# Weight-split subtraction and the schedule of the background modulation work over the six stages

A Trainium2 kernel in Tile, reviewed for correctness before it was run.

## The reference

~~~python
import math
import jax, jax.numpy as jnp
from jax import lax
import numpy as np
D_MODEL = 1024
BATCH = 1
SEQ = 256
DEPTH = 2
N_MIXERS = 2
N_HEADS = 8
HEAD_DIM = D_MODEL // N_HEADS
DIFF_HALF = HEAD_DIM // 2
MOBA_BLOCK = 256
MOBA_TOPK = 3
Q_BLOCK = 128
D_FF = -(-8 * D_MODEL // (3 * 256)) * 256
N_BUCKETS = 32
MAX_EXACT = N_BUCKETS // 2
MAX_DISTANCE = 2048
N_MOBA_LAYERS = (DEPTH + 1) // 2
N_DIFF_LAYERS = DEPTH // 2
RMS_EPS = 1e-6
NEG_INF = -1e30
def rms_norm(x, g):
    x32 = x.astype(jnp.float32)
    y = x32 * lax.rsqrt(jnp.mean(x32 * x32, axis=-1, keepdims=True) + RMS_EPS)
    return (y * g.astype(jnp.float32)).astype(x.dtype)
def t5_bucket(rel):
    n = jnp.maximum(rel, 0)
    nf = jnp.maximum(n, 1).astype(jnp.float32)
    large = MAX_EXACT + (jnp.log(nf / MAX_EXACT) / math.log(MAX_DISTANCE / MAX_EXACT)
                         * (N_BUCKETS - MAX_EXACT)).astype(jnp.int32)
    large = jnp.minimum(large, N_BUCKETS - 1)
    return jnp.where(n < MAX_EXACT, n, large)
def moba_attention(h, w_qkv, w_o, rel_table):
    B, S, _ = h.shape
    pad = (-S) % MOBA_BLOCK
    s_pad = S + pad
    nb = s_pad // MOBA_BLOCK
    nq = s_pad // Q_BLOCK
    k_sel_n = min(MOBA_TOPK, nb)
    q, k, v = jnp.split(h @ w_qkv, 3, axis=-1)
    def heads(t):
        t = t.reshape(B, S, N_HEADS, HEAD_DIM).transpose(0, 2, 1, 3)
        return jnp.pad(t, ((0, 0), (0, 0), (0, pad), (0, 0)))
    q = heads(q) * (HEAD_DIM ** -0.5)
    k, v = heads(k), heads(v)
    k_blk = k.reshape(B, N_HEADS, nb, MOBA_BLOCK, HEAD_DIM)
    v_blk = v.reshape(B, N_HEADS, nb, MOBA_BLOCK, HEAD_DIM)
    k_mean = jnp.mean(k_blk, axis=3)
    q_blocks = q.reshape(B, N_HEADS, nq, Q_BLOCK, HEAD_DIM).transpose(2, 0, 1, 3, 4)
    b_idx = jnp.arange(B)[:, None, None, None]
    h_idx = jnp.arange(N_HEADS)[None, :, None, None]
    table_t = rel_table.T
    def one_block(args):
        qb, qi = args
        q_pos = qi * Q_BLOCK + jnp.arange(Q_BLOCK)
        own = qi // (MOBA_BLOCK // Q_BLOCK)
        gate = jnp.einsum('bhqd,bhnd->bhqn', qb, k_mean).astype(jnp.float32)
        gate = jnp.where(jnp.arange(nb) < own, gate, NEG_INF)
        _, sel = lax.top_k(gate, k_sel_n)
        slot_valid = jnp.repeat(jnp.arange(k_sel_n) < own, MOBA_BLOCK)
        k_sel = k_blk[b_idx, h_idx, sel].reshape(B, N_HEADS, Q_BLOCK, k_sel_n * MOBA_BLOCK, HEAD_DIM)
        v_sel = v_blk[b_idx, h_idx, sel].reshape(B, N_HEADS, Q_BLOCK, k_sel_n * MOBA_BLOCK, HEAD_DIM)
        k_pos_sel = (sel[..., None] * MOBA_BLOCK + jnp.arange(MOBA_BLOCK)).reshape(
            B, N_HEADS, Q_BLOCK, k_sel_n * MOBA_BLOCK)
        bias_sel = table_t[h_idx, t5_bucket(q_pos[None, None, :, None] - k_pos_sel)]
        s_sel = jnp.einsum('bhqd,bhqkd->bhqk', qb, k_sel).astype(jnp.float32) + bias_sel.astype(jnp.float32)
        s_sel = jnp.where(slot_valid, s_sel, NEG_INF)
        k_own = lax.dynamic_slice_in_dim(k, own * MOBA_BLOCK, MOBA_BLOCK, axis=2)
        v_own = lax.dynamic_slice_in_dim(v, own * MOBA_BLOCK, MOBA_BLOCK, axis=2)
        k_pos_own = own * MOBA_BLOCK + jnp.arange(MOBA_BLOCK)
        rel_own = q_pos[:, None] - k_pos_own[None, :]
        bias_own = jnp.moveaxis(rel_table[t5_bucket(rel_own)], -1, 0)
        s_own = jnp.einsum('bhqd,bhkd->bhqk', qb, k_own).astype(jnp.float32) + bias_own[None].astype(jnp.float32)
        s_own = jnp.where(rel_own >= 0, s_own, NEG_INF)
        p = jax.nn.softmax(jnp.concatenate([s_sel, s_own], axis=-1), axis=-1).astype(v.dtype)
        n_sel = k_sel_n * MOBA_BLOCK
        return (jnp.einsum('bhqk,bhqkd->bhqd', p[..., :n_sel], v_sel)
                + jnp.einsum('bhqk,bhkd->bhqd', p[..., n_sel:], v_own))
    o = lax.map(one_block, (q_blocks, jnp.arange(nq)))
    o = o.transpose(1, 0, 3, 2, 4).reshape(B, s_pad, D_MODEL)[:, :S]
    return o @ w_o
def diff_attention(h, w_qkv, w_o, lam, subln_g, rel_table, layer_idx):
    B, S, _ = h.shape
    nq = S // Q_BLOCK
    lambda_init = 0.8 - 0.6 * math.exp(-0.3 * layer_idx)
    q, k, v = jnp.split(h @ w_qkv, 3, axis=-1)
    q = q.reshape(B, S, N_HEADS, 2, DIFF_HALF).transpose(0, 2, 3, 1, 4) * (DIFF_HALF ** -0.5)
    k = k.reshape(B, S, N_HEADS, 2, DIFF_HALF).transpose(0, 2, 3, 1, 4)
    v = v.reshape(B, S, N_HEADS, HEAD_DIM).transpose(0, 2, 1, 3)
    lam32 = lam.astype(jnp.float32)
    lam_full = (jnp.exp(jnp.sum(lam32[0] * lam32[1])) - jnp.exp(jnp.sum(lam32[2] * lam32[3]))
                + lambda_init)
    q_blocks = q.reshape(B, N_HEADS, 2, nq, Q_BLOCK, DIFF_HALF).transpose(3, 0, 1, 2, 4, 5)
    k_pos = jnp.arange(S)
    def one_block(args):
        qb, qi = args
        q_pos = qi * Q_BLOCK + jnp.arange(Q_BLOCK)
        rel = q_pos[:, None] - k_pos[None, :]
        bias = jnp.moveaxis(rel_table[t5_bucket(rel)], -1, 0)
        s = jnp.einsum('bhcqd,bhckd->bhcqk', qb, k).astype(jnp.float32) + bias[None, :, None].astype(jnp.float32)
        s = jnp.where(rel >= 0, s, NEG_INF)
        p = jax.nn.softmax(s, axis=-1)
        a = p[:, :, 0] - lam_full * p[:, :, 1]
        return jnp.einsum('bhqk,bhkd->bhqd', a.astype(v.dtype), v)
    o = lax.map(one_block, (q_blocks, jnp.arange(nq)))
    o = o.transpose(1, 2, 0, 3, 4).reshape(B, N_HEADS, S, HEAD_DIM)
    o = rms_norm(o, subln_g) * (1.0 - lambda_init)
    o = o.transpose(0, 2, 1, 3).reshape(B, S, D_MODEL)
    return o @ w_o
def swiglu(h, w_in, w_out):
    g, u = jnp.split(h @ w_in, 2, axis=-1)
    return (jax.nn.silu(g) * u) @ w_out
def first_inputs(seed: int = 0) -> dict:
    key = jax.random.key(seed)
    ks = jax.random.split(key, 16)
    f32 = jnp.float32
    D = D_MODEL
    return {
        "x": jax.random.normal(ks[0], (BATCH, SEQ, D), f32),
        "c": jax.random.normal(ks[1], (BATCH, D), f32),
        "rel_bias": 0.5 * jax.random.normal(ks[2], (N_BUCKETS, N_HEADS), f32),
        "ada_w": jax.random.normal(ks[3], (DEPTH, D, 6 * D), f32) * D ** -0.5,
        "ada_b": 0.01 * jax.random.normal(ks[4], (DEPTH, 6 * D), f32),
        "norm_g": 1.0 + 0.1 * jax.random.normal(ks[5], (DEPTH, 4, D), f32),
        "moba_w_qkv": jax.random.normal(ks[6], (N_MOBA_LAYERS, D, 3 * D), f32) * D ** -0.5,
        "moba_w_o": jax.random.normal(ks[7], (N_MOBA_LAYERS, D, D), f32) * D ** -0.5,
        "diff_w_qkv": jax.random.normal(ks[8], (N_DIFF_LAYERS, D, 3 * D), f32) * D ** -0.5,
        "diff_w_o": jax.random.normal(ks[9], (N_DIFF_LAYERS, D, D), f32) * D ** -0.5,
        "diff_lambda": 0.1 * jax.random.normal(ks[10], (N_DIFF_LAYERS, 4, DIFF_HALF), f32),
        "diff_subln_g": 1.0 + 0.1 * jax.random.normal(ks[11], (N_DIFF_LAYERS, HEAD_DIM), f32),
        "ffn_w_in": jax.random.normal(ks[12], (DEPTH, D, 2 * D_FF), f32) * D ** -0.5,
        "ffn_w_out": jax.random.normal(ks[13], (DEPTH, D_FF, D), f32) * D_FF ** -0.5,
    }
def first_block(x, c, rel_bias, ada_w, ada_b, norm_g, moba_w_qkv, moba_w_o, diff_w_qkv, diff_w_o,
              diff_lambda, diff_subln_g, ffn_w_in, ffn_w_out):
    c_act = jax.nn.silu(c)
    for i in range(DEPTH):
        mod = (c_act @ ada_w[i] + ada_b[i])[:, None, :]
        sh_a, sc_a, g_a, sh_f, sc_f, g_f = jnp.split(mod, 6, axis=-1)
        h = rms_norm(x, norm_g[i, 0]) * (1.0 + sc_a) + sh_a
        if i % N_MIXERS == 0:
            y = moba_attention(h, moba_w_qkv[i // 2], moba_w_o[i // 2], rel_bias)
        else:
            y = diff_attention(h, diff_w_qkv[i // 2], diff_w_o[i // 2], diff_lambda[i // 2],
                               diff_subln_g[i // 2], rel_bias, i)
        x = x + g_a * rms_norm(y, norm_g[i, 1])
        h = rms_norm(x, norm_g[i, 2]) * (1.0 + sc_f) + sh_f
        x = x + g_f * rms_norm(swiglu(h, ffn_w_in[i], ffn_w_out[i]), norm_g[i, 3])
    return x
DEPTH_2 = 1
N_MIXERS_2 = 3
CONF_CONV_WIDTH = 31
POOL_WINDOWS = (2, 4, 8, 16)
POOL_GROUPS = len(POOL_WINDOWS)
POOL_GROUP_DIM = D_MODEL // POOL_GROUPS
SHORT_CONV_WIDTH = 3
FFN_CONV_WIDTH = 3
D_FF_2 = 2816
LN_EPS = 1e-5
N_A = (DEPTH_2 + N_MIXERS_2 - 1) // N_MIXERS_2
N_B = (DEPTH_2 + N_MIXERS_2 - 2) // N_MIXERS_2
N_C = (DEPTH_2 + N_MIXERS_2 - 3) // N_MIXERS_2
def rmsnorm(x, g):
    x32 = x.astype(jnp.float32)
    y = x32 * lax.rsqrt(jnp.mean(x32 * x32, axis=-1, keepdims=True) + RMS_EPS)
    return y.astype(x.dtype) * g
def layernorm(x, g, b):
    x32 = x.astype(jnp.float32)
    mu = jnp.mean(x32, axis=-1, keepdims=True)
    var = jnp.mean(jnp.square(x32 - mu), axis=-1, keepdims=True)
    y = (x32 - mu) * lax.rsqrt(var + LN_EPS)
    return y.astype(x.dtype) * g + b
def causal_dwconv(x, w):
    k, ch = w.shape
    return lax.conv_general_dilated(
        x, w[:, None, :].astype(x.dtype), window_strides=(1,), padding=[(k - 1, 0)],
        dimension_numbers=("NWC", "WIO", "NWC"), feature_group_count=ch)
def conformer_conv_module(h, w1, b1, dw_w, dw_b, ln_g, ln_b, w2, b2):
    u = h @ w1 + b1
    a, gt = jnp.split(u, 2, axis=-1)
    u = a * jax.nn.sigmoid(gt)
    u = causal_dwconv(u, dw_w) + dw_b
    u = jax.nn.silu(layernorm(u, ln_g, ln_b))
    return u @ w2 + b2
def pooling_mixer(h, group_w, group_b, ch_scale):
    bsz, t_len, d = h.shape
    h32 = h.astype(jnp.float32)
    cs = jnp.cumsum(h32, axis=1)
    pos = jnp.arange(1, t_len + 1, dtype=jnp.float32)[None, :, None]
    means = []
    for g, w in enumerate(POOL_WINDOWS):
        csg = cs[..., g * POOL_GROUP_DIM:(g + 1) * POOL_GROUP_DIM]
        prev = jnp.pad(csg, ((0, 0), (w, 0), (0, 0)))[:, :t_len]
        means.append((csg - prev) / jnp.minimum(pos, float(w)))
    pooled = (jnp.concatenate(means, axis=-1) - h32).astype(h.dtype)
    pooled = pooled.reshape(bsz, t_len, POOL_GROUPS, POOL_GROUP_DIM)
    mixed = jnp.einsum("btgc,gcd->btgd", pooled, group_w).reshape(bsz, t_len, d)
    return (mixed + group_b) * ch_scale
def short_conv_mixer(h, w_in, w_conv, w_out):
    bcx = h @ w_in
    gb, gc, v = jnp.split(bcx, 3, axis=-1)
    return (gb * causal_dwconv(gc * v, w_conv)) @ w_out
def conv_ffn(h, w_up, dw_w, dw_b, w_down):
    u = causal_dwconv(h @ w_up, dw_w) + dw_b
    gt, v = jnp.split(u, 2, axis=-1)
    return (jax.nn.silu(gt) * v) @ w_down
def second_inputs(seed: int = 0) -> dict:
    key = jax.random.key(seed)
    ks = iter(jax.random.split(key, 40))
    d, f = D_MODEL, D_FF_2
    def nrm(shape, scale):
        return scale * jax.random.normal(next(ks), shape, jnp.float32)
    def gain(shape):
        return 1.0 + nrm(shape, 0.05)
    return {
        "x": nrm((BATCH, SEQ, d), 1.0),
        "c": nrm((BATCH, d), 1.0),
        "mod_w": nrm((DEPTH_2, d, 6 * d), 0.5 * d ** -0.5),
        "mod_b": nrm((DEPTH_2, 6 * d), 0.02),
        "norm_pre_mix": gain((DEPTH_2, d)),
        "norm_post_mix": gain((DEPTH_2, d)),
        "norm_pre_ffn": gain((DEPTH_2, d)),
        "norm_post_ffn": gain((DEPTH_2, d)),
        "a_pw1_w": nrm((N_A, d, 2 * d), d ** -0.5),
        "a_pw1_b": nrm((N_A, 2 * d), 0.02),
        "a_dw_w": nrm((N_A, CONF_CONV_WIDTH, d), CONF_CONV_WIDTH ** -0.5),
        "a_dw_b": nrm((N_A, d), 0.02),
        "a_ln_g": gain((N_A, d)),
        "a_ln_b": nrm((N_A, d), 0.02),
        "a_pw2_w": nrm((N_A, d, d), d ** -0.5),
        "a_pw2_b": nrm((N_A, d), 0.02),
        "b_group_w": nrm((N_B, POOL_GROUPS, POOL_GROUP_DIM, POOL_GROUP_DIM), POOL_GROUP_DIM ** -0.5),
        "b_group_b": nrm((N_B, d), 0.02),
        "b_scale": gain((N_B, d)),
        "c_in_w": nrm((N_C, d, 3 * d), d ** -0.5),
        "c_conv_w": nrm((N_C, SHORT_CONV_WIDTH, d), SHORT_CONV_WIDTH ** -0.5),
        "c_out_w": nrm((N_C, d, d), d ** -0.5),
        "f_up_w": nrm((DEPTH_2, d, 2 * f), d ** -0.5),
        "f_dw_w": nrm((DEPTH_2, FFN_CONV_WIDTH, 2 * f), FFN_CONV_WIDTH ** -0.5),
        "f_dw_b": nrm((DEPTH_2, 2 * f), 0.02),
        "f_down_w": nrm((DEPTH_2, f, d), f ** -0.5),
    }
def second_block(x, c, mod_w, mod_b, norm_pre_mix, norm_post_mix, norm_pre_ffn, norm_post_ffn,
              a_pw1_w, a_pw1_b, a_dw_w, a_dw_b, a_ln_g, a_ln_b, a_pw2_w, a_pw2_b,
              b_group_w, b_group_b, b_scale,
              c_in_w, c_conv_w, c_out_w,
              f_up_w, f_dw_w, f_dw_b, f_down_w):
    c_act = jax.nn.silu(c)
    for i in range(DEPTH_2):
        mod = c_act @ mod_w[i] + mod_b[i]
        sh_m, sc_m, gt_m, sh_f, sc_f, gt_f = [m[:, None, :] for m in jnp.split(mod, 6, axis=-1)]
        h = rmsnorm(x, norm_pre_mix[i]) * (1.0 + sc_m) + sh_m
        kind, slot = i % N_MIXERS_2, i // N_MIXERS_2
        if kind == 0:
            y = conformer_conv_module(h, a_pw1_w[slot], a_pw1_b[slot], a_dw_w[slot], a_dw_b[slot],
                                      a_ln_g[slot], a_ln_b[slot], a_pw2_w[slot], a_pw2_b[slot])
        elif kind == 1:
            y = pooling_mixer(h, b_group_w[slot], b_group_b[slot], b_scale[slot])
        else:
            y = short_conv_mixer(h, c_in_w[slot], c_conv_w[slot], c_out_w[slot])
        x = x + gt_m * rmsnorm(y, norm_post_mix[i])
        h = rmsnorm(x, norm_pre_ffn[i]) * (1.0 + sc_f) + sh_f
        y = conv_ffn(h, f_up_w[i], f_dw_w[i], f_dw_b[i], f_down_w[i])
        x = x + gt_f * rmsnorm(y, norm_post_ffn[i])
    return x
def setup_inputs(seed=0):
    out = dict(first_inputs(seed))
    for name, value in second_inputs(seed + 1).items():
        if name != "x":
            out[name + "_2"] = value
    return out
def reference(
    x, c, rel_bias, ada_w, ada_b, norm_g, moba_w_qkv, moba_w_o, diff_w_qkv, diff_w_o,
    diff_lambda, diff_subln_g, ffn_w_in, ffn_w_out, c_2, mod_w_2, mod_b_2, norm_pre_mix_2,
    norm_post_mix_2, norm_pre_ffn_2, norm_post_ffn_2, a_pw1_w_2, a_pw1_b_2, a_dw_w_2, a_dw_b_2,
    a_ln_g_2, a_ln_b_2, a_pw2_w_2, a_pw2_b_2, b_group_w_2, b_group_b_2, b_scale_2, c_in_w_2,
    c_conv_w_2, c_out_w_2, f_up_w_2, f_dw_w_2, f_dw_b_2, f_down_w_2,
):
    x = first_block(
        x, c, rel_bias, ada_w, ada_b, norm_g, moba_w_qkv, moba_w_o, diff_w_qkv, diff_w_o,
        diff_lambda, diff_subln_g, ffn_w_in, ffn_w_out,
    )
    return second_block(
        x, c_2, mod_w_2, mod_b_2, norm_pre_mix_2, norm_post_mix_2, norm_pre_ffn_2,
        norm_post_ffn_2, a_pw1_w_2, a_pw1_b_2, a_dw_w_2, a_dw_b_2, a_ln_g_2, a_ln_b_2,
        a_pw2_w_2, a_pw2_b_2, b_group_w_2, b_group_b_2, b_scale_2, c_in_w_2, c_conv_w_2,
        c_out_w_2, f_up_w_2, f_dw_w_2, f_dw_b_2, f_down_w_2,
    )
_drawn_inputs = setup_inputs
def setup_inputs(seed=0):
    import zlib
    import numpy as np
    out = dict(_drawn_inputs(seed))
    spreads = {}
    factors = {'mod_b_2': 2.814,
     'norm_pre_mix_2': 5.671,
     'norm_post_mix_2': 6.04,
     'norm_pre_ffn_2': 4.676,
     'norm_post_ffn_2': 6.213,
     'a_pw1_b_2': 8.0,
     'a_dw_b_2': 7.641,
     'a_ln_g_2': 5.156,
     'a_ln_b_2': 8.0,
     'a_pw2_b_2': 8.0,
     'f_dw_b_2': 8.0}
    for name, (base, spread) in spreads.items():
        noise = np.random.default_rng([zlib.crc32(name.encode()), seed]).standard_normal(out[name].shape)
        drawn = base * np.exp(spread * noise) if base else spread * noise
        out[name] = __import__('jax').numpy.asarray(drawn.astype(out[name].dtype))
    for name, factor in factors.items():
        out[name] = (out[name] * factor).astype(out[name].dtype)
    return out
~~~

## The kernel before

This version passed the check below.

Parts that the change does not touch are left out, as marked.

~~~python
import math
from contextlib import ExitStack
import numpy as np
import concourse.bass as bass
import concourse.tile as tile
from concourse import mybir
from concourse.masks import make_identity
from concourse._compat import with_exitstack
F32 = mybir.dt.float32
F32R = mybir.dt.float32r
AF = mybir.ActivationFunctionType
ALU = mybir.AluOpType
PSUM = bass.MemoryType.PSUM
DRAM = bass.MemoryType.DRAM
P = 128
S = 256
D = 1024
NH = 8
DH = 128
FF = 2816
NK = D // P
EPS = 1e-6
LN_EPS = 1e-5
CW = 31
N_BUCKETS = 32
MAX_DISTANCE = 2048
BIG = 1e30
DVE_TILES = 2
PE_TILES = tuple(range(DVE_TILES, D // P))
UW = S + CW
def bucket_rows():
    exact = N_BUCKETS // 2
    rel = np.maximum(255 - np.arange(384), 0)
    nf = np.maximum(rel, 1).astype(np.float32)
    large = exact + (np.log(nf / np.float32(exact)) / np.float32(math.log(MAX_DISTANCE / exact))
                     * np.float32(N_BUCKETS - exact)).astype(np.int32)
    large = np.minimum(large, N_BUCKETS - 1)
    b = np.where(rel < exact, rel, large)
    return (b[None, :] == np.arange(N_BUCKETS)[:, None]).astype(np.float32)
@with_exitstack
def net(ctx: ExitStack, tc: tile.TileContext, a, out):
    nc = tc.nc
    def pool(name, bufs, **kw):
        return ctx.enter_context(tc.tile_pool(name=name, bufs=bufs, **kw))
    one = pool("one", 1)
    rawp = pool("rawp", 4)
    hlp = pool("hlp", 8)
    coef = pool("coef", 3)
    two = pool("two", 2)
    work = pool("work", 10)
    small = pool("small", 4)
    big = pool("big", 1)
    acc = pool("acc", 4, space=PSUM)
    up = pool("up", 2, space=PSUM)
    tr = pool("tr", 2, space=PSUM)
    dram = pool("dram", 1, space=DRAM)
    newest = {}
    spare = ["v", "oh", "ol"]
    def load(parts):
        if spare:
            raw = big.tile([P, 2048], F32, name="raw0", tag=spare.pop())
        else:
            raw = rawp.tile([P, 2048], F32, name="raw")
        for dst, src in parts(raw):
            nc.sync.dma_start(dst, src)
        return raw
    def parked(*tags):
        rooms = []
        for tag in tags:
            if tag == "q":
                for _ in range(2):
                    t = two.tile([P, 1024], F32R, name="park", tag=tag)
                    rooms.append(t)
            else:
                t = big.tile([P, 2, 1024], F32R, name="park", tag=tag)
                rooms += [t[:, 0, :], t[:, 1, :]]
        return rooms
    def split(raw, blocks=False, rooms=None):
        pieces = []
        for j in range(2):
            r = raw[:, 1024 * j:1024 * j + 1024]
            if rooms:
                h, l = rooms[2 * j], rooms[2 * j + 1]
            else:
                h = hlp.tile([P, 1024], F32R, name="h")
                l = hlp.tile([P, 1024], F32R, name="l")
            if blocks:
                r = raw.rearrange("p (k n) -> p k n", k=8)[:, :, j * P:j * P + P]
                h, l = (t.rearrange("p (k n) -> p k n", k=8) for t in (h, l))
            newest["high"] = nc.scalar.activation(h, r, AF.Copy).ins
            for k in (slice(0, 4), slice(4, 8)) if blocks else (slice(0, 512), slice(512, 1024)):
                newest["split"] = nc.vector.tensor_sub(l[:, k], r[:, k], h[:, k].bitcast(F32)).ins
            pieces.append((h, l))
        return pieces
    def rows_unit(w, k0, c0, rooms=None):
        return split(load(lambda raw: [(
            raw.rearrange("p (k n) -> p k n", k=2),
            w[k0 * P:k0 * P + 256, c0:c0 + 1024].rearrange("(k p) n -> p k n", p=P))]), rooms=rooms)
    def cols_unit(w, c):
        return split(load(lambda raw: [(raw.rearrange("p (k n) -> p k n", k=8),
                                        w[:, c:c + 256].rearrange("(k p) n -> p k n", p=P))]), blocks=True)
    def half_unit(w, q, cols, rooms=None):
        def parts(raw):
            v = raw.rearrange("p (k n) -> p k n", k=4)
            return [(v[:, :, i * 256:i * 256 + 256],
                     w[512 * q:512 * q + 512, c:c + 256].rearrange("(k p) n -> p k n", p=P))
                    for i, c in enumerate(cols)]
        return [tuple(t.rearrange("p (k n) -> p k n", k=2) for t in hl) for hl in split(load(parts), rooms=rooms)]
    def mm3(ps, lh, ll, rh, rl, start, stop):
        nc.tensor.matmul(ps, lh, rh, start=start, stop=False, skip_group_check=True)
        nc.tensor.matmul(ps, lh, rl, start=False, stop=False, skip_group_check=True)
        nc.tensor.matmul(ps, ll, rh, start=False, stop=stop, skip_group_check=True)
    ident = one.tile([P, P], F32, name="ident")
    make_identity(nc, ident)
    ones32 = one.tile([P, 32], F32, name="ones32")
    nc.vector.memset(ones32, 1.0)
    mhalf = one.tile([P, 1], F32, name="mhalf")
    nc.gpsimd.memset(mhalf, -0.5)
    x = one.tile([P, 2, D], F32, name="x")
    def silu_vec(src, name, queue):
        c = one.tile([P, 8], F32, name=name + "_v")
        queue.dma_start(c, src.rearrange("(p k) -> p k", p=P))
        cs = one.tile([P, 8], F32, name=name + "_s")
        nc.scalar.activation(cs, c, AF.Silu)
        return cs
    c1 = silu_vec(a["c"][0], "c1", nc.sync)
    c2 = silu_vec(a["c_2"][0], "c2", nc.gpsimd)
    def halves(t):
        return [t[:, 0:512], t[:, 512:1024]]
    def bcast(vec):
        return bass.AP(tensor=vec.tensor, offset=vec.offset, ap=[[0, P], [1, D]])
    def bcast_coef(vec):
        t = coef.tile([P, D], F32, name="coef")
        nc.sync.dma_start(t, bcast(vec))
        return t
    scratch = dram.tile([18, D], F32, name="scratch")
    bquad = one.tile([P, 256], F32, name="bquad")
    gquad = one.tile([P, 256], F32, name="gquad")
    for t in (bquad, gquad):
        nc.gpsimd.memset(t, 0.0)
    def load_quad(vec, t, queue=nc.sync):
        queue.dma_start(t.rearrange("(g r) n -> g r n", r=32)[:, 0, :], vec.rearrange("(g n) -> g n", g=4))
        return t
    def mod_load(w, j, r, halved=False):
        src = w[:, j * D:j * D + D].rearrange("(p k) n -> p k n", k=8)[:, 2 * r:2 * r + 2, :]
        if halved:
            return load(lambda raw: [(raw[:, 1024 * kk:1024 * kk + 1024], src[:, kk, :]) for kk in range(2)])
        return load(lambda raw: [(raw.rearrange("p (k n) -> p k n", k=2), src)])
    def mod_sum(w, j, c):
        t = None
        for r in range(4):
            raw = mod_load(w, j, r)
            for kk in range(2):
                k = 2 * r + kk
                src = raw[:, 1024 * kk:1024 * kk + 1024]
                if k == 0:
                    t = one.tile([P, D], F32, name="gemv")
                with tc.issue_after(newest["split"]):
                    if k == 0:
                        nc.vector.tensor_scalar(t, src, c[:, 0:1], None, op0=ALU.mult)
                    else:
                        nc.vector.scalar_tensor_tensor(t, src, c[:, k:k + 1], t, op0=ALU.mult, op1=ALU.add)
            yield t if r == 3 else None
    def mod_finish(row, j, g, slot):
        if g is not None:
            gq = load_quad(g, gquad)
            if j % 3 == 1:
                nc.vector.scalar_tensor_tensor(row, row, 1.0, gq, op0=ALU.add, op1=ALU.mult)
            else:
                nc.vector.tensor_mul(row, row, gq)
        nc.sync.dma_start(scratch[slot].rearrange("(g n) -> g n", g=4),
                          row.rearrange("(g r) n -> g r n", r=32)[:, 0, :])
    def quads(ps, c, k, src, start, stop):
        for q in range(4):
            nc.tensor.matmul(ps[32 * q:32 * q + 32, 0:256], c[:, k:k + 1].to_broadcast([P, 32]),
                             src[:, 256 * q:256 * q + 256], start=start, stop=stop,
                             tile_position=(0, 32 * q), skip_group_check=True)
    def mod_vector(w, b, j, g, slot, c):
        bq = load_quad(b[j * D:j * D + D], bquad)
        for t in mod_sum(w, j, c):
            if t is None:
                yield
        ps = tr.tile([P, 512], F32, name="tr")
        for q in range(4):
            nc.tensor.matmul(ps[32 * q:32 * q + 32, 0:256], ones32, t[:, 256 * q:256 * q + 256],
                             start=True, stop=True, tile_position=(0, 32 * q), skip_group_check=True)
        row = work.tile([P, 256], F32, name="row", tag="w")
        nc.vector.tensor_add(row, ps[:, 0:256], bq)
        mod_finish(row, j, g, slot)
        done.add(slot)
        yield
    jobs = []
    for layer in range(3):
        if layer < 2:
            w, b, c = a["ada_w"][layer], a["ada_b"][layer], c1
            gains = [a["norm_g"][layer, i] for i in range(4)]
        else:
            w, b, c = a["mod_w_2"][0], a["mod_b_2"][0], c2
            gains = [a[n][0] for n in ("norm_pre_mix_2", "norm_post_mix_2", "norm_pre_ffn_2", "norm_post_ffn_2")]
        g_of = {0: None, 1: gains[0], 2: gains[1], 3: None, 4: gains[2], 5: gains[3]}
        for j in (1, 0, 2, 4, 3, 5):
            jobs.append((w, b, j, g_of[j], layer * 6 + j, c))
    done = set()
    def background():
        for job in jobs[2:]:
            w, b, j, g, slot, c = job
            yield from mod_vector(w, b, j, g, slot, c)
    bg = background()
    plan = {"left": 0, "slots": 0, "skip": 0}
    def bg_plan(steps, slots, skip=0):
        plan.update(left=steps, slots=slots, skip=skip)
    def bg_step():
        if plan["skip"]:
            plan["skip"] -= 1
            return
        if plan["slots"] <= 0:
            return
        n = -(-plan["left"] // plan["slots"])
        plan["slots"] -= 1
        plan["left"] -= n
        for _ in range(n):
            next(bg, None)
    def fetch(layer, j):
        slot = layer * 6 + j
        while slot not in done:
            next(bg)
        return bcast_coef(scratch[slot])
    def first_norm(T):
        bias = [bquad, gquad]
        gain = work.tile([P, 256], F32, name="gain", tag="w")
        nc.gpsimd.memset(gain, 0.0)
        for i, t in enumerate(bias):
            load_quad(jobs[i][1][jobs[i][2] * D:jobs[i][2] * D + D], t, nc.scalar)
        load_quad(jobs[0][3], gain, nc.scalar)
        sums = [acc.tile([P, 512], F32, name="acc") for _ in range(2)]
        cols = []
        for i in range(2):
            w, b, j, g, slot, c = jobs[i]
# ... lines 239 to 246 left out
            row = work.tile([P, 256], F32, name="row", tag="w")
# ... lines 248 to 250 left out
            ps = up.tile([P, 512], F32, name="up")
            for m in range(2):
                nc.tensor.transpose(ps[:, m * P:m * P + P], row[:, m * P:m * P + P], ident)
            col = small.tile([P, 4, 2], F32, name="col")
            nc.vector.tensor_copy(col, ps[:, 0:256].rearrange("p (m q r) -> p q m r", m=2, q=4)[:, :, :, 0])
            cols.append(col.rearrange("p q m -> p (q m)"))
            if i == 0:
                for h in range(2):
                    ss = small.tile([P, 2], F32, name="ss")
# ... lines 260 to 263 left out
                    for n in range(2):
                        t = two.tile([P, 512], F32, name="hn")
                        nc.vector.tensor_scalar(t, src[n], r, None, op0=ALU.mult)
                        ps = tr.tile([P, 512], F32, name="tr")
# ... lines 268 to 274 left out
        def shifted(u):
            for k in (2 * u, 2 * u + 1):
                v = nb[:, k, :]
                with ExitStack() as order:
                    if u:
                        order.enter_context(tc.issue_after(newest["high"]))
                    nc.scalar.activation(T[0][:, k, :], v, AF.Identity, bias=cols[1][:, k:k + 1])
                nc.vector.scalar_tensor_tensor(T[1][:, k, :], v, cols[1][:, k:k + 1], T[0][:, k, :].bitcast(F32),
                                               op0=ALU.add, op1=ALU.subtract)
        return shifted
    nb = big.tile([P, NH, S], F32, name="nb")
    def bias_tiles():
        st = hlp.tile([P, 1024], F32, name="stage", tag="h")
# ... lines 288 to 291 left out
        ps = tr.tile([P, 512], F32, name="tr")
# ... lines 293 to 295 left out
        d = dram.tile([NH, 384], F32, name="biasrows")
        nc.gpsimd.dma_start(d, u)
        tps = []
        for i in range(2):
            tp = hlp.tile([P, 1024], F32, name="toep", tag="l")
# ... lines 301 to 305 left out
        for i, tp in enumerate(tps):
            for j in range(2):
                ps = tr.tile([P, 512], F32, name="tr")
# ... lines 309 to 313 left out
    nlam = one.tile([P, 1], F32, name="nlam")
    def lam_col():
        v = a["diff_lambda"][0]
        t = work.tile([P, 4, 64], F32, name="lamv", tag="w")
        nc.gpsimd.dma_start(t, bass.AP(tensor=v.tensor, offset=v.offset, ap=[[0, P], [64, 4], [1, 64]]))
        e = small.tile([P, 2], F32, name="lame")
        j = work.tile([P, 64], F32, name="lamj", tag="w")
# ... lines 321 to 323 left out
        ex = small.tile([P, 2], F32, name="lamx")
        nc.scalar.activation(ex, e, AF.Exp)
        df = small.tile([P, 1], F32, name="lamd")
        nc.vector.tensor_sub(df, ex[:, 1:2], ex[:, 0:1])
        nc.vector.tensor_scalar(nlam, df, -lam_init, None, op0=ALU.add)
    vcol = one.tile([P, 41], F32, name="vcol")
    fcol = one.tile([P, 4, 44], F32, name="fcol")
    dcol = one.tile([P, DVE_TILES, CW], F32, name="dcol")
    def columns():
        r1 = two.tile([41, P], F32, name="rowsa", tag="kk")
# ... lines 334 to 338 left out
        ps = tr.tile([P, 512], F32, name="tr")
# ... lines 340 to 342 left out
        for i in range(4):
            rf = two.tile([44, P], F32, name="rowsf", tag="kk")
            v = a["f_dw_b_2"][0] if i == 3 else a["f_dw_w_2"][0, i]
            nc.sync.dma_start(rf, v.rearrange("(k p) -> k p", p=P))
            ps = tr.tile([P, 512], F32, name="tr")
            nc.tensor.transpose(ps[:, :44], rf, ident[:44, :44])
            nc.vector.tensor_copy(fcol[:, i, :], ps[:, :44])
        rd = two.tile([CW, DVE_TILES * P], F32, name="rowsd", tag="kk")
        nc.sync.dma_start(rd, a["a_dw_w_2"][0, :, 0:DVE_TILES * P])
        ps = tr.tile([P, 512], F32, name="tr")
# ... lines 353 to 355 left out
    sel = one.tile([P, 32], F32, name="sel")
    taps = one.tile([P, 8, 32], F32, name="taps")
    conv_lhs = {}
    def conv_taps():
        w = a["a_dw_w_2"][0]
        for j in range(4):
            rows = slice(32 * j, 32 * j + 32)
            nc.vector.tensor_copy(sel[rows, :], ident[rows, rows])
        for i in range(2):
            r = work.tile([P, 4, 32], F32, name="tapr", tag="w")
# ... lines 366 to 372 left out
            ps = tr.tile([P, 512], F32, name="tr")
            nc.tensor.transpose(ps[:, 0:P], r.rearrange("p j c -> p (j c)"), ident)
            nc.vector.tensor_copy(taps[:, 4 * i:4 * i + 4, :].rearrange("p m t -> p (m t)"), ps[:, 0:P])
    def conv_weights(ts):
        for t in ts:
            i = PE_TILES.index(t)
            if i < 4:
                if i % 2 == 0:
                    base = big.tile([P, 2, 8, 4, 32], F32, name="dwl", tag=("oh", "ol")[i // 2])
                d = base[:, i % 2]
            elif i == 4:
                d = one.tile([P, 8, 4, 32], F32, name="dwl4", tag="gemv")
            else:
                d = coef.tile([P, 8, 4, 32], F32, name="dwl5", tag="coef")
# ... lines 387 to 391 left out
    def squares(ss, i, src):
        junk = one.tile([P, 512], mybir.dt.bfloat16, name="junk")
        nc.scalar.activation(junk, src, AF.Square, scale=1.0 / 32, accum_out=ss[:, i:i + 1])
    def rstd_of(ss):
        v = small.tile([P, 1], F32, name="var")
        nc.gpsimd.tensor_scalar(v, ss[:, 0:1], ss[:, 1:2], EPS, op0=ALU.add, op1=ALU.add)
        r = small.tile([P, 1], F32, name="rstd")
        nc.gpsimd.tensor_tensor(r, v, mhalf, op=ALU.pow)
        return r
    def scaled(src, by, tag="hn"):
        ss = small.tile([P, 2], F32, name="ss")
        ts = []
        for n in range(2):
            squares(ss, n, src[n])
            t = two.tile([P, 512], F32, name="hn", tag=tag)
# ... lines 407 to 409 left out
    def residual(h, ys, gate):
        ts, r = scaled(ys, halves(gate))
        for n in range(2):
            sl = slice(512 * n, 512 * n + 512)
            nc.vector.scalar_tensor_tensor(x[:, h, sl], ts[n], r, x[:, h, sl], op0=ALU.mult, op1=ALU.add)
    def new_T(name):
        th = big.tile([P, NK, S], F32R, name=name + "h")
        tl = big.tile([P, NK, S], F32R, name=name + "l")
        return th, tl
    def norm_T(h, scale, shift, T):
# ... lines 420 to 422 left out
        for n, t in enumerate(ts):
            ps = tr.tile([P, 512], F32, name="tr")
# ... lines 425 to 432 left out
    def rows_matmul(ps, T, unit, k0, h, nk, ns=(0, 1)):
        last = k0 + 2 == nk
        order = [(i, n) for n in ns for i in range(2)] if last else [(i, n) for i in range(2) for n in ns]
        for i, n in order:
            lh, ll = tok(T, k0 + i, h)
            wh, wl = unit[i]
            sl = slice(512 * n, 512 * n + 512)
            mm3(ps[n], lh, ll, wh[:, sl], wl[:, sl], k0 + i == 0, k0 + i == nk - 1)
    def project(T, w, c0, tags=(), between=None, early=0, before=None):
        ps = [[acc.tile([P, 512], F32, name="acc") for _ in range(2)] for _ in range(2)]
        units = []
        for u in range(4):
            if before:
                before(u)
            units.append(rows_unit(w, 2 * u, c0, parked(*tags) if u == 0 else None))
            bg_step()
            if u == 3:
# ... lines 450 to 466 left out
    def lead(T, w, cols, count):
        units, tiles = [], []
        def half(j, h):
            ps = up.tile([P, 512], F32, name="up")
# ... lines 471 to 476 left out
        for j in range(count):
            units.append([pc for q in range(2) for pc in half_unit(
                w, q, [c + 256 * j for c in cols], parked("v", "nb") if j == q == 0 else None)])
            t = two.tile([P, 2, 512], F32, name="led", tag="q")
            tiles.append(t)
            half(j, 0)
        for j in range(count):
            half(j, 1)
            for b in range(2):
                ps = tr.tile([P, 512], F32, name="tr")
# ... lines 487 to 492 left out
    def col_blocks(T, w, cols, n, count=2):
        yield from lead(T, w, cols, count)
        for j in range(count, n // 2):
            units = [cols_unit(w, c + 256 * j) for c in cols]
            for b in range(2):
                ps = up.tile([P, 512], F32, name="up")
# ... lines 499 to 501 left out
    def block(diff, h, blk, q, kk, v, T):
        nk = P * (blk + 1)
        qs = slice(blk * P, blk * P + P)
        vs = slice(h * DH, h * DH + DH)
        nc2 = 2 if diff else 1
        ps = [p.tile([P, 512], F32, name=n) for p, n in ((up, "up"), (tr, "tr"))[:nc2]]
        mn = small.tile([P, 2], F32, name="mn")
        sm = small.tile([P, 2], F32, name="sm")
        e = []
        for c in range(nc2):
            rows = slice(64 * c, 64 * c + 64) if diff else slice(0, P)
            nc.tensor.matmul(ps[c][:, 0:nk], q[rows, qs], kk[rows, 0:nk], start=True, stop=True)
        for c in range(nc2):
            s = work.tile([P, nk], F32, name="sc", tag="w")
# ... lines 516 to 519 left out
        r = small.tile([P, 2], F32, name="rs")
        nc.vector.reciprocal(r[:, 0:nc2], sm[:, 0:nc2])
        if diff:
            rl = small.tile([P, 1], F32, name="rl")
            nc.vector.scalar_tensor_tensor(rl, r[:, 1:2], nlam, sm[:, 0:1], op0=ALU.mult, op1=ALU.mult)
            nc.vector.scalar_tensor_tensor(e[0], e[1], rl, e[0], op0=ALU.mult, op1=ALU.add)
        else:
            nc.vector.tensor_scalar(e[0], e[0], r[:, 0:1], None, op0=ALU.mult)
        if h < 6:
            yield
        yield
        pt = tr.tile([P, 512], F32, name="tr")
        for i in range(blk + 1):
            nc.tensor.transpose(pt[:, i * P:i * P + P], e[0][:, i * P:i * P + P], ident)
        et = work.tile([P, nk], F32, name="et", tag="w")
        nc.scalar.activation(et, pt[:, 0:nk], AF.Copy)
        po = up.tile([P, 512], F32, name="up")
        for i in range(blk + 1):
            lr = (v[:, i, vs], et[:, i * P:i * P + P])
            nc.tensor.matmul(po[:, 0:P], *(lr[::-1] if diff else lr), start=i == 0, stop=i == blk)
        if not diff:
            nc.scalar.activation(T[0][:, h, qs], po[:, 0:P], AF.Copy)
            nc.vector.tensor_sub(T[1][:, h, qs], po[:, 0:P], T[0][:, h, qs].bitcast(F32))
            return
        ss = small.tile([P, 1], F32, name="oss")
        junk = one.tile([P, 512], mybir.dt.bfloat16, name="junk")
        nc.scalar.activation(junk[:, 0:128], po[:, 0:P], AF.Square, scale=r[:, 0:1], accum_out=ss)
        var = small.tile([P, 1], F32, name="ovar")
        nc.gpsimd.tensor_scalar(var, ss, 1.0 / DH, EPS, op0=ALU.mult, op1=ALU.add)
        rn = small.tile([P, 1], F32, name="orstd")
        nc.gpsimd.tensor_tensor(rn, var, mhalf, op=ALU.pow)
        o = work.tile([P, P], F32, name="on", tag="w")
        nc.vector.tensor_scalar(o, po[:, 0:P], r[:, 0:1], rn, op0=ALU.mult, op1=ALU.mult)
        yield
        pn = tr.tile([P, 512], F32, name="tr")
# ... lines 555 to 558 left out
    def attention(diff, T, w_qkv, w_o, first):
        v = big.tile([P, 2, D], F32, name="v")
# ... lines 561 to 566 left out
        O = new_T("o")
        pairs = []
        flight, waiting = [], []
        def advance(new=None):
            if new is not None:
                flight.append(new)
            for g in flight[::-1] if new is None else [new] + flight[-2::-1]:
                if next(g, flight) is flight:
                    flight.remove(g)
# ... lines 576 to 585 left out
        for i in range(4):
            pq = acc.tile([P, 512], F32, name="acc")
# ... lines 588 to 590 left out
            q = two.tile([P, 2, S], F32, name="q")
            nc.scalar.activation(q, pv, AF.Copy, scale=-float(DH // (2 if diff else 1)) ** -0.5)
            pk = acc.tile([P, 512], F32, name="acc")
            cols_matmul(pk.rearrange("p (b n) -> p b n", b=2), T, cols_unit(w_qkv, D + 256 * i), step)
            bg_step()
            kk = two.tile([P, 2, S], F32, name="kk")
# ... lines 597 to 605 left out
    def swiglu(T, w_in, w_out, hooks):
        NCH = FF // 256
        LAG = 2
        ups, ms, hid, downs = {}, {}, {}, {}
        banks = [[acc.tile([P, 512], F32, name="acc") for _ in range(2)] for _ in range(2)]
        def up_load(j):
            ups[j] = [pc for q in range(2) for pc in half_unit(w_in, q, [256 * j, FF + 256 * j],
                                                               parked("v", "q") if j == q == 0 else None)]
        def up_half(j, h):
            ps = up.tile([P, 512], F32, name="up")
# ... lines 616 to 621 left out
        def gated(ps):
            g = work.tile([P, 256], F32, name="sg", tag="w")
            nc.scalar.activation(g, ps[:, 0:256], AF.Silu)
            m = work.tile([P, 256], F32, name="m", tag="w")
            nc.vector.tensor_mul(m, g, ps[:, 256:512])
            return m
        def parts(v, shape, room=None):
            mh, ml = room or [work.tile(shape, F32R, name=n, tag="w") for n in ("mh", "ml")]
# ... lines 630 to 632 left out
        def turn(j, h):
            m = ms.pop((j, h))
            ps = tr.tile([P, 512], F32, name="tr")
# ... lines 636 to 640 left out
        def up_cols(j):
            units = [cols_unit(w_in, c + 256 * j) for c in (0, FF)]
            kept = two.tile([P, 2, 2, S], F32R, name="kept", tag="q") if j >= NCH - 2 else None
            for b in range(2):
                ps = up.tile([P, 512], F32, name="up")
# ... lines 646 to 649 left out
        def down_half(j, h, ns=(0, 1)):
            for n in ns:
                sl = slice(512 * n, 512 * n + 512)
                for b, (wh, wl) in enumerate(downs[j]):
                    mm3(banks[h][n], *hid[2 * j + b, h], wh[:, sl], wl[:, sl],
# ... lines 655 to 663 left out
        for d in range(NCH):
            ahead = range(d + LAG, min(d + LAG + 1 + (d == NCH - 4), NCH)) if d != NCH - 3 else ()
            for j in ahead:
                up_cols(j)
# ... lines 668 to 672 left out
            if d < NCH - 3:
                down_half(d, 1)
            else:
                late.append(d)
            bg_step()
# ... lines 678 to 682 left out
    def conformer(T, w1, w2, b2):
        lw = conv_lhs
        ud = dram.tile([D, UW], F32, name="ud")
        us = {}
        z = None
        for t, pv in enumerate(col_blocks(T, w1, [0, D], NK)):
            if t == 0:
                z = big.tile([P, NK, S], F32, name="z", tag="nb")
            if t == 4:
                conv_weights(PE_TILES[4:])
            sg = work.tile([P, S], F32, name="sg", tag="w")
            nc.scalar.activation(sg, pv[:, 1, :], AF.Sigmoid, bias=b_pw1[:, 8 + t:9 + t])
            if t in PE_TILES:
                u = two.tile([P, UW], F32, name="up", tag="kk")
            else:
                if not us:
                    ub = big.tile([P, DVE_TILES, UW], F32, name="ud", tag="v")
# ... lines 700 to 707 left out
            for t in ts:
                nc.scalar.activation(z[:, t, :], us[t][:, 0:S], AF.Identity, scale=dcol[:, t, 0:1],
                                     bias=b_dw[:, t:t + 1])
            for i in range(1, CW):
                for t in ts:
                    nc.vector.scalar_tensor_tensor(z[:, t, :], us[t][:, i:i + S], dcol[:, t, i:i + 1], z[:, t, :],
                                                   op0=ALU.mult, op1=ALU.add)
        ends = {}
        def conv_pe(t, h):
            ur = hlp.tile([P, 4, P + 28], F32, name="ur", tag="hl"[t % 2])
            for j in range(4):
                src = ud[t * P:t * P + P, h * P + j:]
                nc.sync.dma_start(ur[32 * j:32 * j + 32], bass.AP(tensor=ud.tensor, offset=src.offset,
                                                                ap=[[UW, 32], [32 * UW, 4], [1, P + 28]]))
            ps = acc.tile([P, 512], F32, name="acc")
            for m in range(8):
                for g in range(4):
                    mm = nc.tensor.matmul(ps[32 * g:32 * g + 32, 0:P], lw[t][:, m, g, :], ur[:, g, 4 * m:4 * m + P],
                                          start=m == 0, stop=m == 7, tile_position=(0, 32 * g), skip_group_check=True)
            ends[t, h] = mm.ins
            nc.scalar.activation(z[:, t, h * P:h * P + P], ps[:, 0:P], AF.Identity, bias=b_dw[:, t:t + 1])
        G = new_T("t")
        def ln_stats(h):
            hs = slice(h * P, h * P + P)
            pss = []
            st = small.tile([P, 2, 6], F32, name="bst")
            for n in range(2):
                ps = tr.tile([P, 512], F32, name="tr")
                for q in range(4):
                    with tc.issue_after(ends[max(PE_TILES[0], min(PE_TILES[-1], 4 * n + q + 2)), h]):
                        nc.tensor.transpose(ps[:, q * P:q * P + P], z[:, 4 * n + q, hs], ident)
                nc.vector.bn_stats(st[:, n, :], ps)
                pss.append(ps)
            mv = small.tile([P, 2], F32, name="bmv")
            nc.vector.bn_aggr(mv, st)
            var = small.tile([P, 1], F32, name="var")
            nc.gpsimd.tensor_scalar(var, mv[:, 1:2], LN_EPS, None, op0=ALU.add)
            r = small.tile([P, 1], F32, name="rstd")
            nc.gpsimd.tensor_tensor(r, var, mhalf, op=ALU.pow)
            ts = []
            for n in range(2):
                t = two.tile([P, 512], F32, name="hn")
                nc.vector.tensor_scalar(t, pss[n], mv[:, 0:1], r, op0=ALU.subtract, op1=ALU.mult)
                ts.append(t)
            return ts
        def ln_apply(h, ts):
            hs = slice(h * P, h * P + P)
            for n, t in enumerate(ts):
                ps = up.tile([P, 512], F32, name="up")
                sv = two.tile([P, 4, P], F32, name="sv", tag="kk")
                for q in range(4):
                    nc.tensor.transpose(ps[:, q * P:q * P + P], t[:, q * P:q * P + P], ident)
                for q in range(4):
                    k = 4 * n + q
                    nc.scalar.activation(sv[:, q, :], ps[:, q * P:q * P + P], AF.Silu, scale=ln_g[:, k:k + 1],
                                         bias=ln_b[:, k:k + 1])
                dst = [g[:, 4 * n:4 * n + 4, hs] for g in G]
                nc.scalar.activation(dst[0], sv, AF.Copy)
                nc.vector.tensor_sub(dst[1], sv, dst[0].bitcast(F32))
        conv_dve(range(DVE_TILES))
        for t in PE_TILES:
            conv_pe(t, 0)
        ts = ln_stats(0)
        for t in PE_TILES[:3]:
            conv_pe(t, 1)
        ln_apply(0, ts)
        for t in PE_TILES[3:]:
            conv_pe(t, 1)
        ts = []
        def between(u):
            if u == 0:
                ts.extend(ln_stats(1))
            elif u == 2:
                ln_apply(1, ts)
        bb = two.tile([P, D], F32, name="bb", tag="q")
        nc.sync.dma_start(bb, bcast(b2))
        for h, ps in project(G, w2, 0, (), between):
            ys = []
            for n in range(2):
                y = two.tile([P, 512], F32, name="y", tag="kk")
                nc.vector.tensor_add(y, ps[n], bb[:, 512 * n:512 * n + 512])
                ys.append(y)
            yield h, ys
    def conv_ffn(T, w_up, w_down):
        NT = FF // P
        banks = [[acc.tile([P, 512], F32, name="acc") for _ in range(2)] for _ in range(2)]
        hid, downs = {}, {}
        blocks = col_blocks(T, w_up, [0, FF], NT)
        def up_tile(t):
            pv = next(blocks)
            zz = two.tile([P, 2, S], F32, name="zz", tag="q")
            for b in range(2):
                f = b * 22 + t
                nc.scalar.activation(zz[:, b, :], pv[:, b, :], AF.Identity, scale=fcol[:, 2, f:f + 1],
                                     bias=fcol[:, 3, f:f + 1])
                for i in range(2):
                    lag = 2 - i
                    nc.vector.scalar_tensor_tensor(zz[:, b, lag:], pv[:, b, 0:S - lag], fcol[:, i, f:f + 1],
                                                   zz[:, b, lag:], op0=ALU.mult, op1=ALU.add)
            g = work.tile([P, 256], F32, name="sg", tag="w")
            nc.scalar.activation(g, zz[:, 0, :], AF.Silu)
            m = work.tile([P, 256], F32, name="m", tag="w")
            nc.vector.tensor_mul(m, g, zz[:, 1, :])
            mh = work.tile([P, S], F32R, name="mh", tag="w")
            ml = work.tile([P, S], F32R, name="ml", tag="w")
            nc.scalar.activation(mh, m, AF.Copy)
            nc.vector.tensor_sub(ml, m, mh.bitcast(F32))
            hid[t] = (mh, ml)
        def down_half(t, h, ns=(0, 1)):
            mh, ml = (m[:, h * P:h * P + P] for m in hid[t])
            wh, wl = downs[t // 2][t % 2]
            for n in ns:
                sl = slice(512 * n, 512 * n + 512)
                mm3(banks[h][n], mh, ml, wh[:, sl], wl[:, sl], t == 0, t == NT - 1)
        late = []
        LAG = 2
        for t in range(NT + LAG):
            if t < NT:
                up_tile(t)
                bg_step()
            d = t - LAG
            if d >= 0:
                if d % 2 == 0:
                    downs[d // 2] = rows_unit(w_down, d, 0)
                down_half(d, 0)
                if d < NT - 4:
                    down_half(d, 1)
                else:
                    late.append(d)
        yield 0, banks[0]
        for n in range(2):
            for d in late:
                down_half(d, 1, (n,))
        yield 1, banks[1]
    T = new_T("t")
    shifted = first_norm(T)
    bias = bias_tiles()
    next(bias)
    hooks = ({4: columns, 6: conv_taps}, {5: lambda: conv_weights(PE_TILES[0:2]), 7: lambda: conv_weights(PE_TILES[2:4])})
    stages = []
    for layer in range(2):
        w_qkv, w_o = ((a["moba_w_qkv"][0], a["moba_w_o"][0]), (a["diff_w_qkv"][0], a["diff_w_o"][0]))[layer]
        stages.append((layer, 2, lambda T, l=layer, q=w_qkv, o=w_o: attention(l == 1, T, q, o, None if l else shifted)))
        stages.append((layer, 5, lambda T, l=layer: swiglu(T, a["ffn_w_in"][l], a["ffn_w_out"][l], hooks[l])))
    stages.append((2, 2, lambda T: conformer(T, a["a_pw1_w_2"][0], a["a_pw2_w_2"][0], a["a_pw2_b_2"][0])))
    stages.append((2, 5, lambda T: conv_ffn(T, a["f_up_w_2"][0], a["f_down_w_2"][0])))
    plans = ((12, 10, 2), (16, 17), (12, 12), (20, 17), (0, 0), (4, 4, 4))
    for i, (layer, gate, run) in enumerate(stages):
        bg_plan(*plans[i])
        for h, ys in run(T):
            if h == 0:
                g = fetch(layer, gate)
                if i + 1 < len(stages):
                    l2, j2 = (layer, 3) if gate == 2 else (layer + 1, 0)
                    scale, shift = halves(fetch(l2, j2 + 1)), halves(fetch(l2, j2))
                    T = new_T("o" if i == 4 else "t")
            residual(h, ys, g)
            if i + 1 < len(stages):
                norm_T(h, scale, shift, T)
            else:
                for n in range(2):
                    sl = slice(512 * n, 512 * n + 512)
                    nc.sync.dma_start(out[0, h * P:h * P + P, sl], x[:, h, sl])
_INS = ["x", "c", "rel_bias", "ada_w", "ada_b", "norm_g", "moba_w_qkv", "moba_w_o", "diff_w_qkv", "diff_w_o",
        "diff_lambda", "diff_subln_g", "ffn_w_in", "ffn_w_out", "c_2", "mod_w_2", "mod_b_2", "norm_pre_mix_2",
        "norm_post_mix_2", "norm_pre_ffn_2", "norm_post_ffn_2", "a_pw1_w_2", "a_pw1_b_2", "a_dw_w_2", "a_dw_b_2",
        "a_ln_g_2", "a_ln_b_2", "a_pw2_w_2", "a_pw2_b_2", "f_up_w_2", "f_dw_w_2", "f_dw_b_2", "f_down_w_2"]
def kernel(**inputs):
    import concourse.bacc as _bacc
    from concourse.bass_utils import run_bass_kernel_spmd as _run
    nc = _bacc.Bacc("TRN2", target_bir_lowering=False, num_devices=1)
    arrays, aps = {}, {}
    host = {n: np.ascontiguousarray(inputs[n]) for n in _INS}
    host["hot"] = bucket_rows()
    host["flip"] = np.ascontiguousarray(np.eye(P, dtype=np.float32)[::-1])
    for n, v in host.items():
        arrays[f"in_{n}_dram"] = v
        aps[n] = nc.dram_tensor(f"in_{n}_dram", v.shape, mybir.dt.from_np(v.dtype), kind="ExternalInput").ap()
    out = nc.dram_tensor("out_0_dram", (1, S, D), F32, kind="ExternalOutput").ap()
    with tile.TileContext(nc) as tc:
        net(tc, aps, out)
    r = _run(nc, [arrays], core_ids=[0])
    return r.results[0]["out_0_dram"]
~~~

## The change

Each weight unit is split into a high and a low float32r part. The low part is now formed by one full-width VectorE subtraction per piece instead of two half-width ones, which halves the instruction count of that step. The background modulation vectors are also spread differently: the first SwiGLU stage takes 30 background steps and the diff-attention stage takes none, so attention keeps VectorE and the load queue to itself.

~~~diff
--- before.py
+++ after.py
@@ -87,10 +87,9 @@
             if blocks:
                 r = raw.rearrange("p (k n) -> p k n", k=8)[:, :, j * P:j * P + P]
                 h, l = (t.rearrange("p (k n) -> p k n", k=8) for t in (h, l))
             newest["high"] = nc.scalar.activation(h, r, AF.Copy).ins
-            for k in (slice(0, 4), slice(4, 8)) if blocks else (slice(0, 512), slice(512, 1024)):
-                newest["split"] = nc.vector.tensor_sub(l[:, k], r[:, k], h[:, k].bitcast(F32)).ins
+            newest["split"] = nc.vector.tensor_sub(l, r, h.bitcast(F32)).ins
             pieces.append((h, l))
         return pieces
     def rows_unit(w, k0, c0, rooms=None):
         return split(load(lambda raw: [(
@@ -850,9 +849,9 @@
         stages.append((layer, 2, lambda T, l=layer, q=w_qkv, o=w_o: attention(l == 1, T, q, o, None if l else shifted)))
         stages.append((layer, 5, lambda T, l=layer: swiglu(T, a["ffn_w_in"][l], a["ffn_w_out"][l], hooks[l])))
     stages.append((2, 2, lambda T: conformer(T, a["a_pw1_w_2"][0], a["a_pw2_w_2"][0], a["a_pw2_b_2"][0])))
     stages.append((2, 5, lambda T: conv_ffn(T, a["f_up_w_2"][0], a["f_down_w_2"][0])))
-    plans = ((12, 10, 2), (16, 17), (12, 12), (20, 17), (0, 0), (4, 4, 4))
+    plans = ((12, 10, 2), (30, 17), (0, 0), (20, 17), (0, 0), (4, 4, 4))
     for i, (layer, gate, run) in enumerate(stages):
         bg_plan(*plans[i])
         for h, ys in run(T):
             if h == 0:
~~~

## The check

The check is the build for the chip, then a run in the instruction-level simulator with its race detector on. The run must end, and the outputs must be finite and agree with the reference within bounds. The ways it can end:

A. it passes
B. a data race: two accesses to the same memory (SBUF, PSUM or DRAM) that nothing orders, a PSUM bank conflict among them
C. a semaphore race: a wait that different increments can meet, or an increment or clear that is not ordered with a wait and can change what the wait sees
D. deadlock or hang: instructions wait on each other for ever, whether the build finds the cycle, the simulator stops, or the run times out
E. NaN or inf turns up in an output or on the way
F. wrong values: finite, but they differ from the reference by more than the check allows
G. a read of memory that was never written or still holds another tile's data, or an access out of bounds
H. the build refuses the kernel: no space, an operand or instruction that the hardware rules do not allow, or a check of the builder such as low-precision accumulation
I. the chip stops the program with an error

## The review, before the run

**Merged subtraction.** `nc.vector.tensor_sub(l, r, h.bitcast(F32))` covers [128, 1024], or [128, 8, 128] on the `blocks` path.
- All three operands have equal shapes on both paths. With `blocks`, `r` is a strided view of `raw`, as it was before.
- `bitcast` on a whole tile is already used in `nc.vector.tensor_sub(ml, m, mh.bitcast(F32))`.
- The union of the two old slices is exactly the new range, so the values are identical.
- `newest["split"]` still names the last VectorE instruction of the piece. Readers of `l` are ordered by tile tracking. Safe.
- The Trainium skill's page "VectorE: DVE Perf Modes" describes a fixed cost per VectorE instruction, so fewer and larger operations is a sound aim.

**Length of a background job.** `mod_sum` yields four times. `mod_vector` passes on three of those yields and yields once more after `done.add(slot)`, so a job is 4 steps. `jobs[2:]` holds 16 jobs, or 64 steps.

Cumulative job ends:
- Layer 0: j2 4, j4 8, j3 12, j5 16.
- Layer 1: j1 20, j0 24, j2 28, j4 32, j3 36, j5 40.
- Layer 2: j1 44, j0 48, j2 52, j4 56, j3 60, j5 64.

**Old plan.** 12, 16, 12, 20, 0, 4 gives totals of 12, 28, 40, 60, 60, 64. Every stage boundary falls on a job boundary.

**New plan.** 12, 30, 0, 20, 0, 4 gives 12, 42, 42, 62, 62, 64. Thirty steps over 17 slots is 13 calls of two and four of one. The final surplus is harmless because of `next(bg, None)`. Every `fetch` target is complete in time: layer 1 needs 36 and layer 2 needs 48, then 60.

Two totals, 42 and 62, now fall inside a job.

**Total 42, across diff attention.** Layer 2 j1 is half summed. Its accumulator is `t = one.tile([P, D], F32, name="gemv")`, in a pool with one slot per tag. The visible attention code allocates nothing under `gemv` and does not touch `bquad`. This is tolerable.

**Total 62, across the conformer.** Layer 2 j5 has taken two steps in the second SwiGLU, so its `gemv` tile is written and owns the only slot. Its last four accumulations and its `ones32` matmuls are traced only in `conv_ffn`. Plan `(4, 4, 4)` skips four calls there, so step 63 follows `up_tile(4)`.

Between the two, at `t == 4`, the conformer runs `conv_weights(PE_TILES[4:])`. For `i == 4` that executes `d = one.tile([P, 8, 4, 32], F32, name="dwl4", tag="gemv")`. This tile needs the same single slot, and the slot is released only after all accessors of j5's `t`.

The dependency chain closes into a cycle:
- The first write of `dwl4` waits for the release of `t`.
- That release waits for steps 63 and 64, which sit under `tc.issue_after(newest["split"])`. At step 63 that is the split of `conv_ffn`'s third column group.
- Up to that split, `conv_ffn` asks for 6 `h` tiles from `lead` (one unit is parked), 2 from `downs[0]` and 4 from the column units. That is 12 against `hlp`'s 8 slots per tag, so some must be freed by matmuls on `T`. The parked unit also needs `nb`, which `z` holds.
- `T` comes from `norm_T` on the conformer's output. That output needs `conv_pe(6, ...)`, which reads the `dwl4` weights.

Reordering cannot break this cycle, because every edge is a data, slot or issue-order dependency. The old plan avoided it because j5 did not start until the conformer was over.

**Remaining doubt.** Some `bg_step` calls in `swiglu` are in omitted lines. Both old SwiGLU plans used 17 slots and landed exactly on job boundaries, so at least 17 calls is the natural reading. With that, 62 is exact.

**Other buffers.**
- `bquad` and `gquad` are persistent tiles with tracked reuse.
- `rawp` loads are consumed in order, and two steps per call already occurred before.
- `row` and the `tr` bank are taken only in a job's last step and do not span a boundary.
- The `scratch` rows are distinct per slot.
- There are no hand-written semaphores.

The least trusted place is the shared `gemv` tag against the 62-step total.

Chances: A 8%, B 1%, C 1%, D 84%, E 1%, F 1%, G 2%, H 2%, I 0%.

Forecast: D.

## The result

The version deadlocked.

~~~text
DeadlockException: Deadlock detected!
Tile dwl4_7470 (needed by I-7471, InstTensorTensor from kernel.py::387) is waiting for a slot of tag 'gemv' of pool 'one' (bufs=1); all of that tag's slots are held by gemv_6967.
Tile h_8337 (needed by I-8339, InstActivation from kernel.py::90) is waiting for a slot of tag 'h' (without tag= or offset=, a tile's tag is its name) of pool 'hlp' (bufs=8); all of that tag's slots are held by h_8270, h_8274, h_8315, h_8319, ur_7903, ur_8004, ur_8082, ur_8184.
Tile coef_8411 (needed by I-8412, InstDMACopy from kernel.py::133) is waiting for a slot of tag 'coef' (without tag= or offset=, a tile's tag is its name) of pool 'coef' (bufs=3); all of that tag's slots are held by coef_8407, coef_8409, dwl5_7479.
Tile park_8560 (needed by I-8566, InstActivation from kernel.py::90) is waiting for a slot of tag 'nb' of pool 'big' (bufs=1); all of that tag's slots are held by z_7334.
Tile raw_8606 (needed by I-8607, InstDMACopy from kernel.py::65) is waiting for a slot of tag 'raw' (without tag= or offset=, a tile's tag is its name) of pool 'rawp' (bufs=4); all of that tag's slots are held by raw_8335, raw_8381, raw_8561, raw_8568.
If the tiles on a line above must be live at the same time, raise bufs= for their tag or give some of them another tag.
  line 886, in kernel: with tile.TileContext(nc) as tc:
~~~

## The repair

A later version passed the same check. Against the failing version:

~~~diff
--- before.py
+++ after.py
@@ -844,19 +844,19 @@
     next(bias)
     hooks = ({4: columns, 6: conv_taps}, {5: lambda: conv_weights(PE_TILES[0:2]), 7: lambda: conv_weights(PE_TILES[2:4])})
     stages = []
     for layer in range(2):
         w_qkv, w_o = ((a["moba_w_qkv"][0], a["moba_w_o"][0]), (a["diff_w_qkv"][0], a["diff_w_o"][0]))[layer]
         stages.append((layer, 2, lambda T, l=layer, q=w_qkv, o=w_o: attention(l == 1, T, q, o, None if l else shifted)))
         stages.append((layer, 5, lambda T, l=layer: swiglu(T, a["ffn_w_in"][l], a["ffn_w_out"][l], hooks[l])))
     stages.append((2, 2, lambda T: conformer(T, a["a_pw1_w_2"][0], a["a_pw2_w_2"][0], a["a_pw2_b_2"][0])))
     stages.append((2, 5, lambda T: conv_ffn(T, a["f_up_w_2"][0], a["f_down_w_2"][0])))
-    plans = ((12, 10, 2), (30, 17), (0, 0), (20, 17), (0, 0), (4, 4, 4))
+    plans = ((12, 10, 2), (16, 17), (12, 12), (20, 17), (0, 0), (4, 4, 4))
     for i, (layer, gate, run) in enumerate(stages):
         bg_plan(*plans[i])
         for h, ys in run(T):
             if h == 0:
                 g = fetch(layer, gate)
                 if i + 1 < len(stages):
                     l2, j2 = (layer, 3) if gate == 2 else (layer + 1, 0)
                     scale, shift = halves(fetch(l2, j2 + 1)), halves(fetch(l2, j2))
                     T = new_T("o" if i == 4 else "t")
~~~

## Why

The fault is in the new schedule line, `plans = ((12, 10, 2), (30, 17), (0, 0), (20, 17), (0, 0), (4, 4, 4))`.

A background job is four steps, and `jobs[2:]` holds sixteen jobs, so there are 64 steps. The old plan reached 12, 28, 40 and 60 steps after its first four stages. The new one reaches 12, 42, 42 and 62. Fifteen jobs end at step 60, so the last job, layer 2 `j` = 5, has taken two of its four steps when the conformer begins. Its accumulator, `t = one.tile([P, D], F32, name="gemv")`, has been written and still has readers to come. The plan gives the conformer no slots. `(4, 4, 4)` then skips four calls, so step 63 is traced after `up_tile(4)` in `conv_ffn`.

In code order the tiles are:
1. `gemv_6967`, the holder, written before the conformer.
2. `dwl4_7470`, the waiter, made by `d = one.tile([P, 8, 4, 32], F32, name="dwl4", tag="gemv")`.
3. The `ur` tiles, then `h_8337`.
4. `coef_8411`, `park_8560` and `raw_8606`.
5. Steps 63 and 64, the last accesses of the accumulator.

`dwl4_7470` waits for `gemv_6967`, because pool `one` has one slot per tag. The holder can be released only after steps 63 and 64, and these depend on the waiter as follows.

`dwl4` serves `PE_TILES[4]`, which is `t` = 6. One `conv_pe` call makes 39 numbers: 2 tiles, 4 DMAs, 32 matmuls and 1 activation. `ln_stats` makes 23 and `ln_apply` 24. The steps 7903, 8004, 8082, 8184 are therefore 78+23, 78 and 78+24. They match the tag `h` tiles of (`t`, `h`) = (6, 0), (2, 1), (4, 1) and (6, 1). The first needs `dwl4`. The others stand behind it because `acc` tiles are first written in code order.

These four and two units' `h` tiles fill the eight slots that `h_8337` wants. A `rows_unit` load makes a tile and one DMA, so `raw_8335`, two numbers earlier, is the input of that split and cannot be freed. The four `rawp` slots are held, and `raw_8606` waits. The load of step 63 comes later in the same tag, so it never starts and the cycle is closed. The `coef` and `nb` lines follow from the same stall: `dwl5_7479` and `z_7334` belong to the stuck conformer.

The repair is the `plans` line alone. With `(16, 17), (12, 12)` the totals are 12, 28, 40 and 60 again, so `gemv` is idle when `dwl4` needs it. That removes the cycle for this schedule, and does not merely silence the check. The shared tag remains, so another plan that leaves a job open across the conformer would meet it again.

The merged line `newest["split"] = nc.vector.tensor_sub(l, r, h.bitcast(F32)).ins` is kept in the repair and has nothing to do with the deadlock.

By the same count `(28, 17), (0, 0)` would also give 40 and 60; not run. The message does not name the job behind `gemv_6967`, and some of the SwiGLU stage's lines are left out, so its identity rests on the step count.

## On a chip

There is nothing to run on a chip: `DeadlockException` is raised at `with tile.TileContext(nc) as tc:`, before a program exists. The slot conflict is real and not a matter of the checker's strictness, because the code needs the accumulator and the `dwl4` weights live in one slot at the same time. This rests on the code and the tool message.

## The review in hindsight

The review was right. The deciding step was turning the plan into running totals and setting them against four-step jobs: "Layer 2 j5 has taken two steps in the second SwiGLU, so its `gemv` tile is written and owns the only slot." It then found the second user of that slot, `dwl4`, and named `conv_ffn` as the place where the holder's last accesses are traced.

One step holds but sits later than the point the tool reports. The review closes the cycle through `tc.issue_after(newest["split"])` and the count "That is 12 against `hlp`'s 8 slots per tag" in `conv_ffn`. The tool shows the `h` tag already exhausted at `h_8337`, before the conformer's `coef` fetches, with four `ur` tiles among the holders. `ur = hlp.tile([P, 4, P + 28], F32, name="ur", tag="hl"[t % 2])` shows that those tiles share the tag. The `rawp` path, by which the load of step 63 is itself blocked, was not followed either. Neither point alters the cycle or the letter.

## What to carry to other kernels

When work is cut into steps and spread by a schedule table, compute the running total at every stage boundary and check whether it falls inside a job. A job left open keeps its single-slot tile alive into the next stage, so look for every other tile that borrows the same `tag=` there. When steps are moved between stages, recompute these totals: here 16 and 12 became 30 and 0, and the surplus of two steps left a job open across the stage that borrows its slot.
